# A change to a kernel

A Trainium2 kernel in Tile. Each change is traced through the code before it is run; then its result is given, and at the end why.

## The reference

~~~python
import math
import jax, jax.numpy as jnp
from jax import lax
import numpy as np
D_MODEL = 2048
BATCH = 1
SEQ = 256
DEPTH = 1
CHUNK = 64
Q_BLOCK = 128
EPS = 1e-6
ROPE_THETA = 10000.0
RET_HEADS = 8
RET_QK_DIM = 128
RET_V_DIM = 256
RET_QK_W = RET_HEADS * RET_QK_DIM
RET_V_W = RET_HEADS * RET_V_DIM
MLA_HEADS = 16
Q_LORA = 512
KV_LORA = 512
QK_NOPE = 128
QK_ROPE = 64
V_HEAD = 128
MLA_QK_DIM = QK_NOPE + QK_ROPE
MLA_V_W = MLA_HEADS * V_HEAD
D_FF = 4 * D_MODEL
IN_SPLITS = (RET_QK_W, RET_QK_W, RET_V_W, RET_V_W, Q_LORA, KV_LORA, QK_ROPE, D_MODEL, D_MODEL)
N_IN = sum(IN_SPLITS)
kernel_name = "hybrid_retention_mla_gated_encoder"
def _rmsnorm(x, g):
    x32 = x.astype(jnp.float32)
    y = x32 * lax.rsqrt(jnp.mean(x32 * x32, axis=-1, keepdims=True) + EPS)
    return (y * g.astype(jnp.float32)).astype(x.dtype)
def _rope(t, positions):
    half = t.shape[-1] // 2
    inv = ROPE_THETA ** (-jnp.arange(half, dtype=jnp.float32) / half)
    ang = positions.astype(jnp.float32)[..., None] * inv
    cos = jnp.cos(ang)[:, :, None, :]
    sin = jnp.sin(ang)[:, :, None, :]
    t32 = t.astype(jnp.float32)
    t1, t2 = t32[..., :half], t32[..., half:]
    out = jnp.concatenate([t1 * cos - t2 * sin, t2 * cos + t1 * sin], axis=-1)
    return out.astype(t.dtype)
def _retention(q, k, v):
    B, S, H, dk = q.shape
    dv = v.shape[-1]
    nc = S // CHUNK
    log_gamma = jnp.log(1.0 - 2.0 ** (-5.0 - jnp.arange(H, dtype=jnp.float32)))
    def to_chunks(t):
        return t.reshape(B, nc, CHUNK, H, t.shape[-1]).transpose(1, 0, 3, 2, 4)
    pos = jnp.arange(CHUNK, dtype=jnp.float32)
    lg = log_gamma[:, None]
    intra = jnp.exp(lg[..., None] * jnp.abs(pos[:, None] - pos[None, :]))
    q_dec = jnp.exp(lg * (pos + 1.0))
    k_dec = jnp.exp(lg * (CHUNK - 1.0 - pos))
    c_dec = jnp.exp(log_gamma * CHUNK)
    def step(state, inp):
        qi, ki, vi = inp
        s = jnp.einsum('bhnd,bhmd->bhnm', qi, ki) * intra
        o = (jnp.einsum('bhnm,bhme->bhne', s, vi)
             + jnp.einsum('bhnd,bhde->bhne', qi * q_dec[..., None], state))
        state = state * c_dec[:, None, None] + jnp.einsum(
            'bhmd,bhme->bhde', ki * k_dec[..., None], vi)
        return state, o
    state0 = jnp.zeros((B, H, dk, dv), jnp.float32)
    _, o = lax.scan(step, state0, (to_chunks(q), to_chunks(k), to_chunks(v)))
    return o.transpose(1, 0, 3, 2, 4).reshape(B, S, H, dv)
def _block_causal_attention(q, k, v, scale):
    B, S, H, dqk = q.shape
    nb = S // Q_BLOCK
    qb = q.reshape(B, nb, Q_BLOCK, H, dqk).transpose(1, 0, 2, 3, 4)
    key_chunk = jnp.arange(S) // CHUNK
    def one(args):
        qi, bi = args
        q_chunk = (bi * Q_BLOCK + jnp.arange(Q_BLOCK)) // CHUNK
        mask = key_chunk[None, :] <= q_chunk[:, None]
        s = jnp.einsum('bqhd,bkhd->bhqk', qi, k,
                       preferred_element_type=jnp.float32) * scale
        s = jnp.where(mask, s, -jnp.inf)
        p = jax.nn.softmax(s, axis=-1).astype(v.dtype)
        return jnp.einsum('bhqk,bkhe->bqhe', p, v)
    o = lax.map(one, (qb, jnp.arange(nb)))
    return o.transpose(1, 0, 2, 3, 4).reshape(B, S, H, v.shape[-1])
def _mixer(u, positions, w_in, ret_norm_g, w_ret_o, q_a_norm_g, w_q_b,
           kv_a_norm_g, w_kv_b, w_mla_o, w_out):
    B, S, _ = u.shape
    proj = u @ w_in
    offs = []
    acc = 0
    for w in IN_SPLITS[:-1]:
        acc += w
        offs.append(acc)
    (r_q, r_k, r_v, r_g, c_q, c_kv, k_pe, g_ret, g_mla) = jnp.split(proj, offs, axis=-1)
    rq = _rope(r_q.reshape(B, S, RET_HEADS, RET_QK_DIM), positions).astype(jnp.float32)
    rk = _rope(r_k.reshape(B, S, RET_HEADS, RET_QK_DIM), positions).astype(jnp.float32)
    rk = rk * (RET_QK_DIM ** -0.5)
    rv = r_v.reshape(B, S, RET_HEADS, RET_V_DIM).astype(jnp.float32)
    ry = _retention(rq, rk, rv)
    mu = jnp.mean(ry, axis=-1, keepdims=True)
    var = jnp.mean(jnp.square(ry - mu), axis=-1, keepdims=True)
    ry = ((ry - mu) * lax.rsqrt(var + EPS)).reshape(B, S, RET_V_W) * ret_norm_g.astype(jnp.float32)
    ry = ry.astype(u.dtype) * jax.nn.silu(r_g)
    y_ret = ry @ w_ret_o
    q = (_rmsnorm(c_q, q_a_norm_g) @ w_q_b).reshape(B, S, MLA_HEADS, MLA_QK_DIM)
    q_nope, q_pe = q[..., :QK_NOPE], _rope(q[..., QK_NOPE:], positions)
    kv = (_rmsnorm(c_kv, kv_a_norm_g) @ w_kv_b).reshape(B, S, MLA_HEADS, QK_NOPE + V_HEAD)
    k_nope, v = kv[..., :QK_NOPE], kv[..., QK_NOPE:]
    k_pe = _rope(k_pe.reshape(B, S, 1, QK_ROPE), positions)
    qf = jnp.concatenate([q_nope, q_pe], axis=-1)
    kf = jnp.concatenate([k_nope, jnp.broadcast_to(k_pe, (B, S, MLA_HEADS, QK_ROPE))], axis=-1)
    my = _block_causal_attention(qf, kf, v, MLA_QK_DIM ** -0.5)
    y_mla = my.reshape(B, S, MLA_V_W) @ w_mla_o
    merged = jax.nn.sigmoid(g_ret) * y_ret + jax.nn.sigmoid(g_mla) * y_mla
    return merged @ w_out
def setup_inputs(seed: int = 0) -> dict:
    key = jax.random.key(seed)
    ks = jax.random.split(key, 20)
    f32 = jnp.float32
    def nrm(k, shape, fan_in):
        return jax.random.normal(k, shape, f32) * (fan_in ** -0.5)
    def gain(k, shape):
        return 1.0 + 0.02 * jax.random.normal(k, shape, f32)
    x = jax.random.normal(ks[0], (BATCH, SEQ, D_MODEL), f32)
    start = jax.random.randint(ks[1], (BATCH, 1), 0, 4096, dtype=jnp.int32)
    positions = (start + jnp.arange(SEQ, dtype=jnp.int32)[None, :]).astype(jnp.int32)
    return {
        "x": x,
        "positions": positions,
        "norm_mix_g": gain(ks[2], (DEPTH, D_MODEL)),
        "w_in": nrm(ks[3], (DEPTH, D_MODEL, N_IN), D_MODEL),
        "ret_norm_g": gain(ks[4], (DEPTH, RET_V_W)),
        "w_ret_o": nrm(ks[5], (DEPTH, RET_V_W, D_MODEL), RET_V_W),
        "q_a_norm_g": gain(ks[6], (DEPTH, Q_LORA)),
        "w_q_b": nrm(ks[7], (DEPTH, Q_LORA, MLA_HEADS * MLA_QK_DIM), Q_LORA),
        "kv_a_norm_g": gain(ks[8], (DEPTH, KV_LORA)),
        "w_kv_b": nrm(ks[9], (DEPTH, KV_LORA, MLA_HEADS * (QK_NOPE + V_HEAD)), KV_LORA),
        "w_mla_o": nrm(ks[10], (DEPTH, MLA_V_W, D_MODEL), MLA_V_W),
        "w_out": nrm(ks[11], (DEPTH, D_MODEL, D_MODEL), D_MODEL),
        "norm_mlp_g": gain(ks[12], (DEPTH, D_MODEL)),
        "w_up": nrm(ks[13], (DEPTH, D_MODEL, D_FF), D_MODEL),
        "w_down": nrm(ks[14], (DEPTH, D_FF, D_MODEL), D_FF),
        "norm_f_g": gain(ks[15], (D_MODEL,)),
    }
def reference(x, positions, norm_mix_g, w_in, ret_norm_g, w_ret_o, q_a_norm_g, w_q_b,
              kv_a_norm_g, w_kv_b, w_mla_o, w_out, norm_mlp_g, w_up, w_down, norm_f_g):
    h = x
    for l in range(DEPTH):
        u = _rmsnorm(h, norm_mix_g[l])
        h = h + _mixer(u, positions, w_in[l], ret_norm_g[l], w_ret_o[l], q_a_norm_g[l],
                       w_q_b[l], kv_a_norm_g[l], w_kv_b[l], w_mla_o[l], w_out[l])
        z = _rmsnorm(h, norm_mlp_g[l]) @ w_up[l]
        h = h + jnp.square(jax.nn.relu(z)) @ w_down[l]
    return _rmsnorm(h, norm_f_g)
_drawn_inputs = setup_inputs
def setup_inputs(seed=0):
    import zlib
    import numpy as np
    out = dict(_drawn_inputs(seed))
    spreads = {}
    factors = {'norm_mix_g': 3.887,
     'ret_norm_g': 22.912,
     'q_a_norm_g': 24.533,
     'kv_a_norm_g': 26.908,
     'norm_mlp_g': 12.366,
     'norm_f_g': 20.905}
    for name, (base, spread) in spreads.items():
        noise = np.random.default_rng([zlib.crc32(name.encode()), seed]).standard_normal(out[name].shape)
        drawn = base * np.exp(spread * noise) if base else spread * noise
        out[name] = __import__('jax').numpy.asarray(drawn.astype(out[name].dtype))
    for name, factor in factors.items():
        out[name] = (out[name] * factor).astype(out[name].dtype)
    return out
~~~

## The kernel

This version passes the check below. Parts that the changes do not touch are left out, as marked.

~~~python
import math
from contextlib import ExitStack
import numpy as np
import concourse.bass as bass
import concourse.bacc as bacc
import concourse.tile as tile
from concourse import mybir
from concourse._compat import with_exitstack
from concourse.bass_utils import run_bass_kernel_spmd
F32 = mybir.dt.float32
F32R = mybir.dt.float32r
I32 = mybir.dt.int32
AF = mybir.ActivationFunctionType
ALU = mybir.AluOpType
P = 128
S = 256
D = 2048
KT = D // P
LORA = 512
LT = LORA // P
RH = 8
MH = 16
# ... lines 23 to 29 left out
INV_2PI = float(np.float32(1.0 / (2.0 * math.pi)))
C1 = 6.28125
C2 = float(np.float32(2.0 * math.pi - C1))
C3 = float(np.float32(2.0 * math.pi - C1 - C2))
V_MIX, V_RET, V_QA, V_KV, V_MLP = 0, 16, 32, 36, 40
N_VEC = 56
# ... lines 36 to 51 left out
def _decay():
    lg = np.log(1.0 - 2.0 ** (-5.0 - np.arange(RH)))[None, :, None, None]
# ... lines 54 to 61 left out
    return np.ascontiguousarray(d.reshape(P, RH, 256).astype(np.float32))
@with_exitstack
def block_kernel(ctx: ExitStack, tc: tile.TileContext, A):
    nc = tc.nc
    V, SC, G, PE = nc.vector, nc.scalar, nc.gpsimd, nc.tensor
    act = ctx.enter_context(tc.tile_pool(name="act", bufs=6))
    wp = ctx.enter_context(tc.tile_pool(name="wp", bufs=3))
    cp = ctx.enter_context(tc.tile_pool(name="cp", bufs=1))
    sm = ctx.enter_context(tc.tile_pool(name="sm", bufs=2))
    pmm = ctx.enter_context(tc.tile_pool(name="pmm", bufs=4, space=bass.MemoryType.PSUM))
    pat = ctx.enter_context(tc.tile_pool(name="pat", bufs=4, space=bass.MemoryType.PSUM))
    def big(name, dt=F32, shape=(P, KT, S)):
        return act.tile(list(shape), dt, tag="act16", name=name)
    class Pair:
        def __init__(self, name):
            self.t = [big(f"{name}{i}", F32R, (P, KT // 2, 2, S)) for i in range(2)]
        def both(self, k):
            return self.t[k // 8][:, k % 8].rearrange("p j n -> p (j n)")
        def hi(self, k, sl=slice(None)):
            return self.t[k // 8][:, k % 8, 0, sl]
        def lo(self, k, sl=slice(None)):
            return self.t[k // 8][:, k % 8, 1, sl]
        def span(self, k, n):
            b = self.t[k // 8][:, k % 8 : k % 8 + n]
            return b[:, :, 0], b[:, :, 1]
    class Lora:
        def __init__(self, t):
            self.t = t
        def both(self, k):
            return self.t[:, k].rearrange("p j n -> p (j n)")
        def hi(self, k, sl=slice(None)):
            return self.t[:, k, 0, sl]
        def lo(self, k, sl=slice(None)):
            return self.t[:, k, 1, sl]
    def mmps(name):
        return pmm.tile([P, 512], F32, tag="mm", name=name)
    def atps(name):
        return pat.tile([P, 512], F32, tag="at", name=name)
    uid = [0]
    def weights(src, shape):
        uid[0] += 1
        u = uid[0]
        raw = wp.tile(shape, F32, tag="raw", name=f"wr{u}")
        nc.sync.dma_start(raw, src)
        hi = wp.tile(shape, F32R, tag="hi", name=f"wh{u}")
        SC.copy(hi, raw)
        lo = wp.tile(shape, F32R, tag="lo", name=f"wl{u}")
        V.tensor_tensor(out=lo, in0=raw, in1=hi.bitcast(F32), op=ALU.subtract)
        return hi, lo
    def t_pass1(out, w, x, ks, start):
        for k in ks:
            PE.matmul(out, w[0][:, k], x.both(k), start=start and k == ks[0], stop=False)
    def t_pass2(out, w, x, ks, stop):
        for k in ks:
            PE.matmul(out[:, :S], w[1][:, k], x.hi(k), start=False, stop=stop and k == ks[-1])
    def t_tile(out, w, x, nk=KT):
        t_pass1(out, w, x, range(nk), True)
        t_pass2(out, w, x, range(nk), True)
    def t_unit(out, src, x):
        t_tile(out, weights(src, [P, KT, P]), x)
    def n_tile(out, w, x, t, k0, nk, start, stop):
        ts = slice(t * P, (t + 1) * P)
        for k in range(nk):
            PE.matmul(out, x.hi(k0 + k, ts), w[0][:, k], start=start and k == 0, stop=False)
            PE.matmul(out, x.lo(k0 + k, ts), w[0][:, k], start=False, stop=False)
        for k in range(nk):
            PE.matmul(out, x.hi(k0 + k, ts), w[1][:, k], start=False, stop=stop and k == nk - 1)
    def join(out, ps):
        t = sm.tile([P, S], F32, tag="join", bufs=2, name="join")
        SC.copy(t, ps[:, S:])
        V.tensor_tensor(out=out, in0=ps[:, :S], in1=t, op=ALU.add)
    def joined(ps):
        t = sm.tile([P, S], F32, tag="val", bufs=2, name="val")
        join(t, ps)
        return t
    def split(hi, lo, val, scale=None):
        if scale is None:
            SC.copy(hi, val)
            V.tensor_tensor(out=lo, in0=val, in1=hi.bitcast(F32), op=ALU.subtract)
        else:
            SC.activation(hi, val, AF.Copy, scale=scale)
# ... lines 143 to 152 stand in the diff
    for j in range(2):
        raw = wp.tile([P, KT, P], F32, tag="raw", name=f"fr{j}")
# ... lines 155 to 162 stand in the diff
        for k in range(k0, k1):
            split(x.hi(k), x.lo(k), xT[:, k], scale=vec[:, V_MIX + k : V_MIX + k + 1])
        for raw, hi, lo, ps in first:
            split(hi[:, ks], lo[:, ks], raw[:, ks])
# ... lines 167 to 211 stand in the diff
    for j in range(2):
        inv = con[:, C_INV + j : C_INV + j + 1]
        sgn = con[:, C_INV + 2 + j : C_INV + 3 + j]
        ang = ip.tile([P, S], F32, tag="ang", bufs=2, name=f"ang{j}")
        V.tensor_scalar(ang, posf, inv, None, op0=ALU.mult)
        kk = ip.tile([P, S], F32, tag="kk", bufs=2, name=f"kk{j}")
        V.tensor_scalar(kk, ang, INV_2PI, MAGIC, op0=ALU.mult, op1=ALU.add)
        V.tensor_scalar(kk, kk, MAGIC, None, op0=ALU.subtract)
        for cc in (C1, C2, C3):
            V.scalar_tensor_tensor(ang, in0=kk, scalar=-cc, in1=ang, op0=ALU.mult, op1=ALU.add)
        own = ip if j == 0 else cp
        cos = own.tile([P, S], F32, name=f"cos{j}")
        sin = own.tile([P, S], F32, name=f"sin{j}")
        V.scalar_tensor_tensor(kk, in0=ang, scalar=-1.0, in1=ang, op0=ALU.mult, op1=ALU.max)
        SC.activation(sin, ang, AF.Sin, scale=sgn)
        SC.activation(cos, kk, AF.Sin, scale=-1.0, bias=halfpi)
        cosx = cp.tile([P, S], F32, name=f"cosx{j}")
        sinx = cp.tile([P, S], F32, name=f"sinx{j}")
        V.tensor_tensor(out=cosx, in0=cos, in1=rxb, op=ALU.mult)
        V.tensor_tensor(out=sinx, in0=sin, in1=rxb, op=ALU.mult)
        tabs.append((cos, sin, cosx, sinx))
# ... lines 233 to 239 stand in the diff
                out=tmp[d : d + step], in0=ps[s : s + step], in1=sin[s : s + step], op=ALU.mult
            )
        V.tensor_tensor(out=out, in0=ps, in1=cos, op=ALU.mult)
        V.tensor_tensor(out=out, in0=out, in1=tmp, op=ALU.add)
# ... lines 244 to 251 stand in the diff
            rope(qk[:, j, h], ps, tabs[0][2], tabs[0][3], 64)
    rv = big("rv", shape=(P, 2, D))
    for c in range(4):
        pss = [mmps(f"rv{c}{t}") for t in range(2)]
        for kq in range(4):
            w = weights(A["w_rv"][4 * c + kq], [P, 4, 512])
            for t in range(2):
                n_tile(pss[t], w, x, t, 4 * kq, 4, kq == 0, kq == 3)
# ... lines 260 to 276 stand in the diff
            PE.matmul(pS[:, S:384], k[:, P:], q[:, P:], start=True, stop=True)
# ... lines 278 to 283 stand in the diff
            PE.matmul(pO[:, S:], sd[:, P:S], v0, start=True, stop=False)
            PE.matmul(pO[:, S:], sd[:, S:], v1, start=False, stop=True)
            on = rp.tile([P, 2, S], F32, tag="on", bufs=2, name=f"on{h}")
            mv = rp.tile([P, 2, 2], F32, tag="mv", bufs=2, name=f"mv{h}")
            rs = rp.tile([P, 2], F32, tag="rs", bufs=2, name=f"rsd{h}")
            for t in range(2):
                st = rp.tile([P, 6], F32, tag="st", bufs=2, name=f"st{h}{t}")
# ... lines 291 to 297 stand in the diff
                    pO[:, t * S : (t + 1) * S],
                    mv[:, t, 0:1],
                    rs[:, t : t + 1],
# ... lines 301 to 306 stand in the diff
                    o = j * S + t * P
                    PE.transpose(pT[:, o : o + P], on[:, t, j * P : (j + 1) * P], ident)
            for j in range(2):
                e = 2 * h + j
                V.scalar_tensor_tensor(
                    sg[:, j],
                    in0=pT[:, j * S : (j + 1) * S],
                    scalar=vec[:, V_RET + e : V_RET + e + 1],
                    in1=sg[:, j],
                    op0=ALU.mult,
# ... lines 317 to 413 stand in the diff
                w = weights(A["w_qpe"][g // 2], [P, 4, LT, P])
                for i in range(4):
# ... lines 416 to 422 stand in the diff
                for i in range(4):
# ... lines 424 to 451 stand in the diff
    for c in range(4):
        cs = slice(c * 512, (c + 1) * 512)
        pss = [mmps(f"wo{c}{t}") for t in range(2)]
        for kq in range(4):
# ... lines 456 to 488 stand in the diff
        (hi, lo), (dh, dl) = w, hs
        PE.matmul(pd[t][c], dh[:, ts], hi[:, cs], start=i == 0, stop=False)
        PE.matmul(pd[t][c], dh[:, ts], lo[:, cs], start=False, stop=False)
        PE.matmul(pd[t][c], dl[:, ts], hi[:, cs], start=False, stop=i == FT - 1)
    tail = []
    for i in range(FT):
        w = weights(A["w_down"][i], [P, D])
        dh = hp.tile([P, S], F32R, tag="dh", bufs=3, name=f"dh{i}")
        dl = hp.tile([P, S], F32R, tag="dl", bufs=3, name=f"dl{i}")
        split(dh, dl, hid[i // KT][:, i % KT])
        if i < FT - LAST:
            for t in range(2):
                for c in range(4):
                    down(i, t, c, w, (dh, dl))
        else:
            tail.append((i, w, (dh, dl)))
    gf = big("gf", shape=(P, D))
    nc.sync.dma_start(gf, A["norm_f_g"].partition_broadcast(P))
    for t in range(2):
        for c in range(4):
            cs = slice(c * 512, (c + 1) * 512)
            for i, w, hs in tail:
                down(i, t, c, w, hs)
            V.scalar_tensor_tensor(
                hn[:, t, cs], in0=pd[t][c], scalar=rh2[:, t : t + 1], in1=hn[:, t, cs],
                op0=ALU.mult, op1=ALU.add,
            )
            SC.activation(pd[t][c], hn[:, t, cs], AF.Square, accum_out=ssf[:, t, c : c + 1])
            V.tensor_tensor(out=hn[:, t, cs], in0=hn[:, t, cs], in1=gf[:, cs], op=ALU.mult)
        V.reduce_sum(rf[:, t : t + 1], ssf[:, t], axis=mybir.AxisListType.X)
        rms(rf[:, t : t + 1], rf[:, t : t + 1], D, 1)
        for c in range(4):
            cs = slice(c * 512, (c + 1) * 512)
            r = rf[:, t : t + 1]
            if c % 2 == 0:
                V.tensor_scalar(hn[:, t, cs], hn[:, t, cs], r, None, op0=ALU.mult)
            else:
                SC.activation(hn[:, t, cs], hn[:, t, cs], AF.Copy, scale=r)
            nc.sync.dma_start(A["out"][t * P : (t + 1) * P, cs], hn[:, t, cs])
def _t_units(w):
    k, n = w.shape
    return np.ascontiguousarray(w.reshape(k // P, P, n // P, P).transpose(2, 1, 0, 3))
def _n_units(w):
    k, n = w.shape
    u = w.reshape(k // 512, 4, P, n // 512, 512).transpose(3, 0, 2, 1, 4)
    return np.ascontiguousarray(u.reshape(-1, P, 4, 512))
def _cols(v):
    return np.asarray(v).reshape(-1, P).T
def kernel(x, positions, norm_mix_g, w_in, ret_norm_g, w_ret_o, q_a_norm_g, w_q_b,
           kv_a_norm_g, w_kv_b, w_mla_o, w_out, norm_mlp_g, w_up, w_down, norm_f_g):
    x2 = np.ascontiguousarray(np.asarray(x).reshape(S, D))
    w_in = np.asarray(w_in)[0]
    offs = np.cumsum([1024, 1024, 2048, 2048, 512, 512, 64, 2048])
    s_rq, s_rk, s_rv, s_rg, s_cq, s_ckv, s_kpe, s_gret, s_gmla = np.split(w_in, offs, axis=1)
    qb = np.asarray(w_q_b)[0].reshape(LORA, MH, 192)
    kvb = np.asarray(w_kv_b)[0].reshape(LORA, MH, 256)
    def four(w):
        u = _t_units(np.ascontiguousarray(w).reshape(LORA, -1))
        return np.ascontiguousarray(u.reshape(-1, 4, P, LT, P).transpose(0, 2, 1, 3, 4))
    rqk = np.stack([_t_units(s_rq), _t_units(s_rk)], axis=1).reshape(16, P, KT, P)
    ins = {
        "x": x2,
        "xt": np.ascontiguousarray(x2.reshape(S, KT, P).transpose(2, 1, 0)),
        "positions": np.ascontiguousarray(np.asarray(positions).reshape(S)),
        "vec": np.ascontiguousarray(
            np.concatenate(
                [_cols(v) for v in (norm_mix_g, ret_norm_g, q_a_norm_g, kv_a_norm_g, norm_mlp_g)], axis=1
            )
        ),
        "con": _consts(),
        "dec": _decay(),
        "w_rqk": rqk,
        "w_rv": _n_units(s_rv),
        "w_rg": _t_units(s_rg),
        "w_gret": _t_units(s_gret),
        "w_ret_o": _t_units(np.asarray(w_ret_o)[0]),
        "w_cq": _t_units(s_cq),
        "w_ckv": _t_units(s_ckv),
        "w_kpe": _t_units(np.concatenate([s_kpe, s_kpe], axis=1))[0],
        "w_gmla": _t_units(s_gmla),
        "w_qpe": four(qb[:, :, 128:]),
        "w_qn": four(qb[:, :, :128]),
        "w_kn": four(kvb[:, :, :128]),
        "w_v": _n_units(np.ascontiguousarray(kvb[:, :, 128:]).reshape(LORA, D)),
        "w_mla_o": _t_units(np.asarray(w_mla_o)[0]),
        "w_out": _n_units(np.asarray(w_out)[0]),
        "w_up": _t_units(np.asarray(w_up)[0]),
        "w_down": np.ascontiguousarray(np.asarray(w_down)[0].reshape(FT, P, D)),
        "norm_f_g": np.ascontiguousarray(np.asarray(norm_f_g).reshape(D)),
    }
    nc = bacc.Bacc("TRN2", target_bir_lowering=False, num_devices=1)
    A = {
        n: nc.dram_tensor(n, a.shape, mybir.dt.from_np(a.dtype), kind="ExternalInput").ap()
        for n, a in ins.items()
    }
    A["out"] = nc.dram_tensor("out", (S, D), F32, kind="ExternalOutput").ap()
    with tile.TileContext(nc) as tc:
        block_kernel(tc, A)
    res = run_bass_kernel_spmd(nc, [ins], core_ids=[0])
    return np.asarray(res.results[0]["out"]).reshape(1, S, D)
~~~

## The check

Each version is built for the chip and then run in the instruction-level simulator with its race detector on. The run must end, and the outputs must be finite and agree with the reference within bounds. A version can fail by a data race, a semaphore race, a deadlock, NaN or inf, wrong values, a read of memory that it has not written, or a refusal by the build. The simulator fills memory that was never written with NaN and refuses most reads of bytes that still belong to an earlier tile. Tile gives a tile its slot at its first write; tiles of one tag take their slots in the order in which the code first writes them, while other ready work may be reordered; a deadlock over slots is found when the kernel is built. The race detector takes semaphore waits and drains, with what follows from them, as order. Queue order serves between TensorE's matmuls and transposes, except in the row-tile case below; on another engine it does not order a compute instruction's write after an earlier compute instruction's read, whatever the distance. It also counts as data races, when nothing orders them, two engines on one PSUM bank and 32-partition quadrant, reads included; two matmuls from different row tiles of one tiling mode into one bank and quadrant; and two Pool instructions in which different Q7 cores both read or both write the same 16 partitions, the cores being counted from each operand's start partition. A wait on an engine's compute instruction covers its earlier compute instructions. Most reads of SBUF or PSUM bytes last written under another tensor's name are refused, padding included.

## Change 1, to the kernel above

~~~diff
--- before.py
+++ after.py
@@ -143,10 +143,19 @@
             V.scalar_tensor_tensor(
                 lo, in0=val, scalar=scale, in1=hi.bitcast(F32), op0=ALU.mult, op1=ALU.subtract
             )
-    vec = cp.tile([P, N_VEC], F32, name="vec")
-    nc.sync.dma_start(vec, A["vec"])
+    ones = cp.tile([P, P], F32, name="ones")
+    G.memset(ones, 1.0)
+    negh = cp.tile([P, 2], F32, name="negh")
+    G.memset(negh, -0.5)
+    halfpi = cp.tile([P, 1], F32, name="halfpi")
+    G.memset(halfpi, math.pi / 2.0)
+    warm = cp.tile([P, 1], F32, name="warm")
+    SC.activation(warm, halfpi, AF.Copy)
+    rctx = ExitStack()
+    rope_pool = rctx.enter_context(tc.tile_pool(name="rope", bufs=2))
     ictx = ExitStack()
     ip = ictx.enter_context(tc.tile_pool(name="ip", bufs=1))
+    vec = cp.tile([P, N_VEC], F32, name="vec")
     xT = big("xT")
     x = Pair("x")
     first = []
@@ -155,8 +164,10 @@
         hi = wp.tile([P, KT, P], F32R, tag="hi", name=f"fh{j}")
         lo = wp.tile([P, KT, P], F32R, tag="lo", name=f"fl{j}")
         first.append((raw, hi, lo, mmps(f"first{j}")))
-    for k0, k1 in ((0, 2), (2, 4), (4, 8), (8, 12), (12, 16)):
+    for k0, k1 in ((0, 1), (1, 2), (2, 4), (4, 8), (8, 12), (12, 16)):
         ks = slice(k0, k1)
+        if k0 == 0:
+            nc.sync.dma_start(vec, A["vec"])
         nc.sync.dma_start(xT[:, ks], A["xt"][:, ks])
         for j, (raw, hi, lo, ps) in enumerate(first):
             nc.sync.dma_start(raw[:, ks], A["w_rqk"][j, :, ks])
@@ -167,45 +178,41 @@
         for raw, hi, lo, ps in first:
             t_pass1(ps, (hi, lo), x, range(k0, k1), k0 == 0)
             t_pass2(ps, (hi, lo), x, range(k0, k1), k1 == KT)
-    ones = cp.tile([P, P], F32, name="ones")
-    G.memset(ones, 1.0)
-    negh = cp.tile([P, 2], F32, name="negh")
-    G.memset(negh, -0.5)
-    halfpi = cp.tile([P, 1], F32, name="halfpi")
-    G.memset(halfpi, math.pi / 2.0)
+    for q in range(4):
+        c = xT[:, 4 * q : 4 * q + 4]
+        G.tensor_tensor(out=c, in0=c, in1=c, op=ALU.mult)
+    qk1 = [mmps("qk10"), mmps("qk11")]
+    t_unit(qk1[0], A["w_rqk"][2], x)
+    for n in (8, 4, 2, 1):
+        V.tensor_tensor(out=xT[:, :n], in0=xT[:, :n], in1=xT[:, n : 2 * n], op=ALU.add)
     con = cp.tile([P, N_CONST], F32, name="con")
     nc.sync.dma_start(con, A["con"])
     posi = ip.tile([P, S], I32, name="posi")
     nc.sync.dma_start(posi, A["positions"].partition_broadcast(P))
     ident = con[:, C_ID : C_ID + P]
     mask = con[:, C_MASK : C_MASK + 384]
-    for q in range(4):
-        c = xT[:, 4 * q : 4 * q + 4]
-        G.tensor_tensor(out=c, in0=c, in1=c, op=ALU.mult)
-    for n in (8, 4, 2, 1):
-        G.tensor_tensor(out=xT[:, :n], in0=xT[:, :n], in1=xT[:, n : 2 * n], op=ALU.add)
     def rms(out, ss, n, width):
         V.tensor_scalar(out, ss, 1.0 / n, EPS, op0=ALU.mult, op1=ALU.add)
         G.tensor_tensor(out=out, in0=out, in1=negh[:, :width], op=ALU.pow)
     def token_rms(sq, n, name):
         pc = atps(f"{name}c")
         for t in range(2):
-            for k, q in enumerate(sq):
-                PE.matmul(
-                    pc[:, t : t + 1], q[:, t * P : (t + 1) * P], ones[:, :1],
-                    start=k == 0, stop=k == len(sq) - 1,
-                )
+            PE.matmul(pc[:, t : t + 1], sq[:, t * P : (t + 1) * P], ones[:, :1], start=True, stop=True)
         r = cp.tile([P, 2], F32, name=f"{name}r")
         rms(r, pc[:, :2], n, 2)
+        rr = rope_pool.tile([P, 2, P], F32, tag="rr", name=f"{name}d")
+        for t in range(2):
+            V.tensor_scalar(rr[:, t], ones, r[:, t : t + 1], None, op0=ALU.mult)
+        return r, rr
+    def token_spread(rr, name):
         pb = atps(f"{name}b")
         for t in range(2):
-            rr = sm.tile([P, P], F32, tag="rr", bufs=1, name=f"{name}{t}")
-            V.tensor_scalar(rr, ones, r[:, t : t + 1], None, op0=ALU.mult)
-            PE.matmul(pb[:, t * P : (t + 1) * P], rr, ident, start=True, stop=True)
-        return r, pb
-    rx, pb = token_rms([xT[:, 0]], D, "rx")
+            PE.matmul(pb[:, t * P : (t + 1) * P], rr[:, t], ident, start=True, stop=True)
+        return pb
+    rx, rr = token_rms(xT[:, 0], D, "rx")
+    t_unit(qk1[1], A["w_rqk"][3], x)
     rxb = cp.tile([P, S], F32, name="rxb")
-    V.tensor_copy(rxb, pb[:, :S])
+    V.tensor_copy(rxb, token_spread(rr, "rx")[:, :S])
     posf = ip.tile([P, S], F32, name="posf")
     V.tensor_copy(posf, posi)
     tabs = []
@@ -233,7 +240,7 @@
     ictx.close()
     def rope(out, ps, cos, sin, step):
         ps = joined(ps)
-        tmp = sm.tile([P, S], F32, tag="rope", bufs=2, name="rope")
+        tmp = rope_pool.tile([P, S], F32, tag="rope", name="rope")
         for d in range(0, P, step):
             s = d + step if (d // step) % 2 == 0 else d - step
             V.tensor_tensor(
@@ -244,8 +251,8 @@
     qk = big("qk", shape=(P, 2, RH, S))
     for h in range(RH):
         for j in range(2):
-            if h == 0:
-                ps = first[j][3]
+            if h < 2:
+                ps = (first[j][3], qk1[j])[h]
             else:
                 ps = mmps(f"qk{h}{j}")
                 t_unit(ps, A["w_rqk"][2 * h + j], x)
@@ -260,17 +267,29 @@
         for t in range(2):
             SC.activation(rv[:, t, c * 512 : (c + 1) * 512], pss[t], AF.Copy, scale=rx[:, t : t + 1])
     ry = Pair("ry")
+    def gate(out, ps):
+        join(out, ps)
+        V.tensor_tensor(out=out, in0=out, in1=rxb, op=ALU.mult)
+        SC.activation(out, out, AF.Sigmoid)
+    def gate_unit(i):
+        pg = mmps(f"gr{i}")
+        t_unit(pg, A["w_gret"][i], x)
+        gate(m1[:, i], pg)
     with tc.tile_pool(name="rp", bufs=1) as rp:
         dec = rp.tile([P, RH, 256], F32, name="dec")
         nc.sync.dma_start(dec, A["dec"])
-        for h in range(RH):
-            sg = rp.tile([P, 2, S], F32, tag="sg", bufs=2, name=f"sg{h}")
-            for j in range(2):
-                pg = mmps(f"rg{h}{j}")
-                t_unit(pg, A["w_rg"][2 * h + j], x)
-                join(sg[:, j], pg)
-                V.tensor_tensor(out=sg[:, j], in0=sg[:, j], in1=rxb, op=ALU.mult)
-            SC.activation(sg, sg, AF.Silu)
+        sgs, sds, ons = {}, {}, {}
+        def ret_gate(u):
+            h, j = divmod(u, 2)
+            if j == 0:
+                sgs[h] = rp.tile([P, 2, S], F32, tag="sg", bufs=2, name=f"sg{h}")
+            pg = mmps(f"rg{u}")
+            t_unit(pg, A["w_rg"][u], x)
+            o = sgs[h][:, j]
+            join(o, pg)
+            V.tensor_tensor(out=o, in0=o, in1=rxb, op=ALU.mult)
+            SC.activation(o, o, AF.Silu)
+        def ret_scores(h):
             q, k = qk[:, 0, h], qk[:, 1, h]
             pS = atps(f"rs{h}")
             PE.matmul(pS[:, :S], k[:, :P], q, start=True, stop=True)
@@ -278,6 +297,9 @@
             sd = rp.tile([P, 384], F32, tag="sd", bufs=2, name=f"sd{h}")
             V.tensor_tensor(out=sd[:, :S], in0=pS[:, :S], in1=dec[:, h], op=ALU.mult)
             V.tensor_tensor(out=sd[:, S:], in0=pS[:, S:384], in1=dec[:, h, :P], op=ALU.mult)
+            sds[h] = sd
+        def ret_values(h):
+            sd = sds.pop(h)
             pO = atps(f"ro{h}")
             v0, v1 = (rv[:, t, h * S : (h + 1) * S] for t in range(2))
             PE.matmul(pO[:, :S], sd[:, :P], v0, start=True, stop=True)
@@ -291,7 +313,7 @@
                 V.bn_stats(st, pO[:, t * S : (t + 1) * S])
                 V.bn_aggr(mv[:, t], st)
             V.tensor_scalar(rs, mv[:, :, 1], EPS, None, op0=ALU.add)
-            G.tensor_tensor(out=rs, in0=rs, in1=negh[:, :2], op=ALU.pow)
+            G.tensor_tensor(out=rs, in0=rs, in1=negh, op=ALU.pow)
             for t in range(2):
                 V.tensor_scalar(
                     on[:, t],
@@ -301,6 +323,9 @@
                     op0=ALU.subtract,
                     op1=ALU.mult,
                 )
+            ons[h] = on
+        def ret_out(h):
+            on, sg = ons.pop(h), sgs.pop(h)
             pT = atps(f"rt{h}")
             for j in range(2):
                 for t in range(2):
@@ -317,97 +342,123 @@
                     op1=ALU.mult,
                 )
             split(*ry.span(2 * h, 2), sg)
-    def gate(out, ps):
-        join(out, ps)
-        V.tensor_tensor(out=out, in0=out, in1=rxb, op=ALU.mult)
-        SC.activation(out, out, AF.Sigmoid)
-    m1 = big("m1")
+        for h in range(RH):
+            ret_gate(2 * h)
+            ret_scores(h)
+            if h:
+                ret_out(h - 1)
+            ret_gate(2 * h + 1)
+            ret_values(h)
+        m1 = big("m1")
+        gate_unit(0)
+        ret_out(RH - 1)
     for i in range(KT):
-        pg, py = mmps(f"gr{i}"), mmps(f"yr{i}")
-        t_unit(pg, A["w_gret"][i], x)
-        gate(m1[:, i], pg)
+        if i:
+            gate_unit(i)
+        py = mmps(f"yr{i}")
         t_unit(py, A["w_ret_o"][i], ry)
         V.tensor_tensor(out=m1[:, i], in0=joined(py), in1=m1[:, i], op=ALU.mult)
     with ExitStack() as mctx:
         cc = big("cc", F32R, shape=(P, 2 * LT, 2, S))
         kpe = cp.tile([P, S], F32, name="kpe")
-        with tc.tile_pool(name="lp", bufs=1) as lp:
-            for s, (w, g) in enumerate((("w_cq", V_QA), ("w_ckv", V_KV))):
-                ct = lp.tile([P, LT, S], F32, tag="ct", bufs=2, name=f"ct{s}")
-                sq = lp.tile([P, LT, S], F32, tag="sq", bufs=1, name=f"sq{s}")
-                for i in range(LT):
-                    pc = mmps(f"c{s}{i}")
-                    t_unit(pc, A[w][i], x)
-                    join(ct[:, i], pc)
-                    V.tensor_tensor(out=ct[:, i], in0=ct[:, i], in1=rxb, op=ALU.mult)
-                    SC.activation(sq[:, i], ct[:, i], AF.Square)
-                _, pb = token_rms([sq[:, k] for k in range(LT)], LORA, f"c{s}")
-                for k in range(LT):
-                    V.tensor_tensor(out=ct[:, k], in0=ct[:, k], in1=pb[:, :S], op=ALU.mult)
-                    o = cc[:, LT * s + k]
-                    split(o[:, 0], o[:, 1], ct[:, k], scale=vec[:, g + k : g + k + 1])
-            pk = mmps("pk")
-            t_unit(pk, A["w_kpe"], x)
-            rope(kpe, pk, tabs[1][2], tabs[1][3], 32)
-        mp = mctx.enter_context(tc.tile_pool(name="mp", bufs=1))
+        lp = ExitStack()
+        lpool = lp.enter_context(tc.tile_pool(name="lp", bufs=1))
+        cts, rrs = [], []
+        def lora_unit(s):
+            ct = lpool.tile([P, LT, S], F32, name=f"ct{s}")
+            sq = lpool.tile([P, LT, S], F32, tag="sq", name=f"sq{s}")
+            for i in range(LT):
+                pc = mmps(f"c{s}{i}")
+                t_unit(pc, A[("w_cq", "w_ckv")[s]][i], x)
+                join(ct[:, i], pc)
+                V.tensor_tensor(out=ct[:, i], in0=ct[:, i], in1=rxb, op=ALU.mult)
+                SC.activation(sq[:, i], ct[:, i], AF.Square)
+            for n in (2, 1):
+                V.tensor_tensor(out=sq[:, :n], in0=sq[:, :n], in1=sq[:, n : 2 * n], op=ALU.add)
+            cts.append((ct, sq))
+        def lora_norm(s):
+            rrs.append(token_rms(cts[s][1][:, 0], LORA, f"c{s}")[1])
+        def lora_split(s):
+            ct = cts[s][0]
+            pb = token_spread(rrs[s], f"c{s}")
+            for k in range(LT):
+                g = (V_QA, V_KV)[s] + k
+                V.tensor_tensor(out=ct[:, k], in0=ct[:, k], in1=pb[:, :S], op=ALU.mult)
+                o = cc[:, LT * s + k]
+                split(o[:, 0], o[:, 1], ct[:, k], scale=vec[:, g : g + 1])
+        lora_unit(0)
+        pk = mmps("pk")
+        t_unit(pk, A["w_kpe"], x)
+        rope(kpe, pk, tabs[1][2], tabs[1][3], 32)
+        lora_norm(0)
+        lora_unit(1)
+        lora_split(0)
         gm = big("gm")
         for i in range(KT):
             pg = mmps(f"gm{i}")
             t_unit(pg, A["w_gmla"][i], x)
             gate(gm[:, i], pg)
+            if i == 0:
+                lora_norm(1)
+            if i == 1:
+                lora_split(1)
+                lp.close()
+                mp = mctx.enter_context(tc.tile_pool(name="mp", bufs=1))
         my = Pair("my")
-        heads = [None] * MH
-        qpes = [None] * 2
-        pend = []
-        def stage1(h):
+        heads, probs, outs = {}, {}, {}
+        def mla_scores(h):
             qn, kn, v, i = heads[h]
-            qpe = qpes[h // 8][:, (h % 8) // 2]
+            qpe = heads[h // 8 * 8, "pe"][:, (h % 8) // 2]
             b = slice(64 * (h % 2), 64 * (h % 2) + 64)
             pS = atps(f"ms{h}")
             PE.matmul(pS[:, :P], qn[:, i, :P], kn[:, i, :P], start=True, stop=False)
             PE.matmul(pS[:, :P], qpe[b, :P], kpe[b, :P], start=False, stop=True)
             PE.matmul(pS[:, P:384], qn[:, i, P:], kn[:, i], start=True, stop=False)
             PE.matmul(pS[:, P:384], qpe[b, P:], kpe[b], start=False, stop=True)
-            pr = mp.tile([P, 384], F32, tag="pr", bufs=2, name=f"pr{h}")
+            pr = mp.tile([P, 384], F32, tag="pr", bufs=3, name=f"pr{h}")
             mx = mp.tile([P, 4], F32, tag="mx", bufs=4, name=f"mx{h}")
-            for j, sl in enumerate((slice(0, P), slice(P, 384))):
-                V.tensor_tensor(out=pr[:, sl], in0=pS[:, sl], in1=mask[:, sl], op=ALU.add)
+            parts = (slice(0, P), slice(P, 384))
+            V.tensor_tensor(out=pr, in0=pS[:, :384], in1=mask, op=ALU.add)
+            for j, sl in enumerate(parts):
                 V.reduce_max(mx[:, j : j + 1], pr[:, sl], axis=mybir.AxisListType.X)
             V.tensor_scalar(mx[:, :2], mx[:, :2], -QK_SCALE, None, op0=ALU.mult)
-            for j, sl in enumerate((slice(0, P), slice(P, 384))):
+            for j, sl in enumerate(parts):
                 SC.activation(
                     pr[:, sl], pr[:, sl], AF.Exp, scale=QK_SCALE, bias=mx[:, j : j + 1],
                     accum_out=mx[:, 2 + j : 3 + j],
                 )
             V.reciprocal(mx[:, 2:], mx[:, 2:])
-            for j, sl in enumerate((slice(0, P), slice(P, 384))):
+            for j, sl in enumerate(parts):
                 V.tensor_scalar(pr[:, sl], pr[:, sl], mx[:, 2 + j : 3 + j], None, op0=ALU.mult)
-            return pr
-        def stage2(h, pr, pm):
-            qn, kn, v, i = heads[h]
+            probs[h] = pr
+        def mla_turn(h):
+            pr = probs[h]
             pT = atps(f"mt{h}")
             for b in range(3):
                 PE.transpose(pT[:, b * P : (b + 1) * P], pr[:, b * P : (b + 1) * P], ident)
             pt = mp.tile([P, 384], F32, tag="pt", bufs=2, name=f"pt{h}")
             SC.copy(pt, pT[:, :384])
+            probs[h] = pt
+        def mla_values(h):
+            qn, kn, v, i = heads[h]
+            pt = probs.pop(h)
+            if h % 2 == 0:
+                outs[h // 2] = atps(f"my{h}")
+            pm = outs[h // 2]
             o = (h % 2) * S
             es = slice(i * P, (i + 1) * P)
             PE.matmul(pm[:, o : o + P], v[:, 0, es], pt[:, :P], start=True, stop=True)
             PE.matmul(pm[:, o + P : o + S], v[:, 0, es], pt[:, P:S], start=True, stop=False)
             PE.matmul(pm[:, o + P : o + S], v[:, 1, es], pt[:, S:], start=False, stop=True)
-        def flush(pend):
-            pm = None
-            for h, pr in pend:
-                if h % 2 == 0:
-                    pm = atps(f"my{h}")
-                stage2(h, pr, pm)
-                if h % 2 == 1:
-                    pv = pm.rearrange("p (j n) -> p j n", j=2)
-                    split(*my.span(h - 1, 2), pv)
+            if h % 2 == 1:
+                pv = outs.pop(h // 2).rearrange("p (j n) -> p j n", j=2)
+                split(*my.span(h - 1, 2), pv)
         cq, ckv = Lora(cc[:, :LT]), Lora(cc[:, LT:])
         set0 = big("set0", shape=(P, 4, 4, S))
         set1 = mp.tile([P, 3, 4, S], F32, name="set1")
-        for g in range(4):
+        mg = Pair("mg")
+        mo = {}
+        def mla_projections(g):
             cur = (set0, set1)[g % 2]
             if g % 2 == 0:
                 qpe = set0[:, 3]
@@ -416,7 +467,8 @@
                     ps = mmps(f"qp{g}{i}")
                     t_tile(ps, (w[0][:, i], w[1][:, i]), cq, LT)
                     rope(qpe[:, i], ps, tabs[1][0], tabs[1][1], 32)
-                qpes[g // 2] = qpe
+                    yield
+                heads[4 * g, "pe"] = qpe
             qn, kn = cur[:, 0], cur[:, 1]
             for dst, src, xx in ((qn, "w_qn", cq), (kn, "w_kn", ckv)):
                 w = weights(A[src][g], [P, 4, LT, P])
@@ -424,28 +476,66 @@
                     ps = mmps(f"{src}{g}{i}")
                     t_tile(ps, (w[0][:, i], w[1][:, i]), xx, LT)
                     join(dst[:, i], ps)
+                    yield
             v = cur[:, 2].rearrange("p (t a) n -> p t (a n)", t=2)
             w = weights(A["w_v"][g], [P, LT, 512])
             for t in range(2):
                 ps = mmps(f"v{g}{t}")
                 n_tile(ps, w, ckv, t, 0, LT, True, True)
                 V.tensor_copy(v[:, t], ps)
+                yield
             for i in range(4):
                 heads[4 * g + i] = (qn, kn, v, i)
-            for h2 in range(2):
-                pend = [(h, stage1(h)) for h in (4 * g + 2 * h2, 4 * g + 2 * h2 + 1)]
-                flush(pend)
-        mg = Pair("mg")
+        def mla_out_begin():
+            for i in range(3):
+                mo[i] = mmps(f"mo{i}"), weights(A["w_mla_o"][i], [P, KT, P])
+                for k in range(0, 12, 4):
+                    t_pass1(*mo[i], my, range(k, k + 4), k == 0)
+                    t_pass2(*mo[i], my, range(k, k + 4), False)
+                    yield
+        def mla_attention(g):
+            plan = {}
+            for i in range(4):
+                for slot, fn in ((2 * i, mla_scores), (2 * i + 4, mla_turn), (2 * i + 6, mla_values)):
+                    plan.setdefault(slot, []).append((fn, 4 * g + i))
+            for slot in range(max(plan) + 1):
+                for fn, h in plan.get(slot, ()):
+                    fn(h)
+                yield
+        def interleave(a, b):
+            for _ in a:
+                next(b, None)
+            for _ in b:
+                pass
+        for g in range(4):
+            interleave(mla_projections(g), mla_attention(g - 1) if g else iter(()))
+        interleave(mla_out_begin(), mla_attention(3))
         for i in range(KT):
-            pm = mmps(f"mo{i}")
-            t_unit(pm, A["w_mla_o"][i], my)
+            if i in mo:
+                t_pass1(*mo[i], my, range(12, KT), False)
+                t_pass2(*mo[i], my, range(12, KT), True)
+                pm = mo[i][0]
+            else:
+                pm = mmps(f"mo{i}")
+                t_unit(pm, A["w_mla_o"][i], my)
             t = joined(pm)
             V.tensor_tensor(out=t, in0=t, in1=gm[:, i], op=ALU.mult)
             V.tensor_tensor(out=t, in0=t, in1=m1[:, i], op=ALU.add)
             split(mg.hi(i), mg.lo(i), t)
+    rctx.close()
     hn = big("hn", shape=(P, 2, D))
     nc.sync.dma_start(hn, A["x"].rearrange("(t p) d -> p t d", p=P))
     hT = Pair("hT")
+    def mlp_turn(c):
+        for jj in range(2):
+            pT = atps(f"ht{c}{jj}")
+            for j in range(2):
+                kt = 4 * c + 2 * jj + j
+                for t in range(2):
+                    o = j * S + t * P
+                    PE.transpose(pT[:, o : o + P], hn[:, t, kt * P : (kt + 1) * P], ident)
+                g = vec[:, V_MLP + kt : V_MLP + kt + 1]
+                split(hT.hi(kt), hT.lo(kt), pT[:, j * S : (j + 1) * S], scale=g)
     hp = ctx.enter_context(tc.tile_pool(name="hp", bufs=1))
     ssh = cp.tile([P, 2, 4], F32, name="ssh")
     rh2 = cp.tile([P, 2], F32, name="rh2")
@@ -456,33 +546,37 @@
             w = weights(A["w_out"][4 * c + kq], [P, 4, 512])
             for t in range(2):
                 n_tile(pss[t], w, mg, t, 4 * kq, 4, kq == 0, kq == 3)
+            if kq == 0 and c:
+                mlp_turn(c - 1)
         for t in range(2):
             V.tensor_tensor(out=hn[:, t, cs], in0=pss[t], in1=hn[:, t, cs], op=ALU.add)
             SC.activation(pss[t], hn[:, t, cs], AF.Square, accum_out=ssh[:, t, c : c + 1])
-        for jj in range(2):
-            pT = atps(f"ht{c}{jj}")
-            for j in range(2):
-                kt = 4 * c + 2 * jj + j
-                for t in range(2):
-                    o = j * S + t * P
-                    PE.transpose(pT[:, o : o + P], hn[:, t, kt * P : (kt + 1) * P], ident)
-                g = vec[:, V_MLP + kt : V_MLP + kt + 1]
-                split(hT.hi(kt), hT.lo(kt), pT[:, j * S : (j + 1) * S], scale=g)
     for t in range(2):
         V.reduce_sum(rh2[:, t : t + 1], ssh[:, t], axis=mybir.AxisListType.X)
     V.tensor_scalar(rh2, rh2, 1.0 / D, EPS, op0=ALU.mult, op1=ALU.add)
     V.reciprocal(rh2, rh2)
+    up = {}
+    for i in range(2):
+        up[i] = mmps(f"z{i}"), weights(A["w_up"][i], [P, KT, P])
+        t_pass1(*up[i], hT, range(12), True)
+        if i == 0:
+            mlp_turn(3)
     hid = [big(f"hid{i}") for i in range(3)]
     hid.append(hp.tile([P, KT, S], F32, name="hid3"))
     for i in range(FT):
-        pz = mmps(f"z{i}")
-        t_unit(pz, A["w_up"][i], hT)
+        if i in up:
+            pz = up[i][0]
+            t_pass1(*up[i], hT, range(12, KT), False)
+            t_pass2(*up[i], hT, range(KT), True)
+        else:
+            pz = mmps(f"z{i}")
+            t_unit(pz, A["w_up"][i], hT)
         z = joined(pz)
         V.scalar_tensor_tensor(hid[i // KT][:, i % KT], in0=z, scalar=0.0, in1=z, op0=ALU.max, op1=ALU.mult)
     pd = [[(mmps if t == 0 else atps)(f"dn{t}{c}") for c in range(4)] for t in range(2)]
     ssf = cp.tile([P, 2, 4], F32, name="ssf")
     rf = cp.tile([P, 2], F32, name="rf")
-    LAST = 3
+    LAST = 2
     def down(i, t, c, w, hs):
         ts = slice(t * P, (t + 1) * P)
         cs = slice(c * 512, (c + 1) * 512)
~~~

### Trace

1. The hunks in order:
 - Constants move ahead of the first loop; new `warm`; new pool `rope`, opened before `ip`.
 - First loop split `(0,1),(1,2),...`; `vec` DMA placed inside it.
 - xT squares stay on Pool, their tree sum goes to Vector; `qk1` adds two "mm" tiles; `token_rms`/`token_spread` split, with `rr` now [P,2,P].
 - `rope` temporary moves pool; `h < 2` reads ready PSUM tiles.
 - Retention cut into `ret_gate/scores/values/out`; `m1` first written inside `rp`.
 - Lora cut into unit/norm/split; `lp` closed and `mp` opened inside the gm loop.
 - MLA becomes interleaved generators over `set0`, `set1`; `pr` gets bufs=3.
 - `mla_out_begin` holds three "mm" tiles; the output loop finishes them.
 - `rctx.close()`; `mlp_turn` delayed by one c; `up` starts two units early; `LAST` becomes 2.

2. First loop. Trip (0,1) starts each PSUM tile at k=0; later trips pass `start=False`; `k1 == KT` gives the stop at k=15. `vec` is written by DMA before the first `split(... scale=vec[...])`. `warm` reads `halfpi`, already memset, and nothing reads `warm`. Closed.

3. The sum on Vector: n=8 adds xT[8:16] into [0:8], then 4, 2, 1, so `xT[:, 0]` is the total. The output coincides exactly with in0 and is disjoint from in1, and both operands are in SBUF from partition 0. In `token_rms` the t=1 matmul with `start=True` lands in the same bank as t=0; the Trainium skill's PSUM page says such a start clears bits, not data, and column 0 is already a finished one-matmul group. Closed.

4. "mm" slots: first0, first1, qk10, qk11 fill four. Nothing else in that tag is written until `rope` at h=0 drains `first[0][3]`. The tables need only pat tiles and `rxb`. Weights: two first sets plus qk10 use three slots; qk11 reuses the first, whose readers are already issued. No cycle.

5. Act slots (six): xT, x0, x1, qk, rv, ry0; ry1 takes xT's. m1 is first written by `gate_unit(0)`, after `ret_scores(7)` has made qk's last read, so it takes that slot. cc takes rv's, gm and one later tile take ry's, and the x slots go free after the gm loop: m1, cc, gm, set0, my0, my1 are six. mg0 and mg1 are first written after the interleaves, when cc and set0 are done. hn, hT and hid follow: hn + hT0 + hT1 + three hid = 6. No cycle.

6. Space, taking `con` as 516 words (its constant lines are left out): act 98304 + wp 73728 + cp about 11328 + sm 4096 + rope 4096 = 191552. mp adds pr 4608, pt 3072, mx 128, set1 12288 = 20096, total 211648. rp adds about 19648, total 211200. After `rctx.close()` hp adds 22528: 209984. On the same count the kernel before the change reached 172032 + 11296 + 6656 + 22528 = 212512 and was accepted. Every new peak is lower. Pool nesting: rope outside ip, then rp, then lp closed before mp opens, mp closed before rope. Closed.

7. Default tags: do `ct0` and `ct1` share one bufs=1 slot? The unchanged `cosx = cp.tile(..., name=f"cosx{j}")` keeps both tables live through `tabs` in a bufs=1 pool, so distinct names have distinct slots. `sq` has one slot: sq1 is first written in `lora_unit(1)`, after `lora_norm(0)` has read sq0. Closed.

8. Retention rotation. At h: gate(2h), scores(h), out(h-1), gate(2h+1), values(h). sg, bufs=2: h and h-1 live; h-2 was consumed in the previous trip. `on` h is written after out(h-1) is issued. Last trip h=7, then `gate_unit(0)`, then `ret_out(7)` inside `rp`. Order is sound.

9. Attention slots. Head i has scores at 2i, turn at 2i+4, values at 2i+6. Slot 6 runs values(0), turn(1), scores(3), so pt needs two and pr at most three. pm is held from values of an even head to values of the next one; four pat banks suffice.

10. Which bytes does the interleaving expose? K, Q and V alternate: `cur = (set0, set1)[g % 2]`, so proj(1) writes set1 while attention(0) reads set0, and proj(2) writes set0[:, 0:3] while attention(1) reads set1. That part is safe.

11. The rope part does not alternate: `if g % 2 == 0: qpe = set0[:, 3]`. Both g=0 and g=2 write the same bytes, and the reader is `qpe = heads[h // 8 * 8, "pe"][:, (h % 8) // 2]`. Heads 4 to 7 (attention(1)) use key (0,"pe"), which is set0[:, 3] as filled at g=0. The loop runs `interleave(mla_projections(2), mla_attention(1))`. Does proj(2) overwrite before those reads?

12. By hand; each trip advances a, then b one slot:
 - trip 1: `rope(qpe[:, 0], ...)` from `w_qpe[1]`; slot 0: scores(4) reads qpe[2], still old, correct.
 - trip 2: writes qpe[1]; slot 1 empty.
 - trip 3: writes qpe[2], now heads 12 and 13; slot 2: scores(5) reads qpe[2], rows 64:128, which hold head 13's rotated query.
 - trip 4: writes qpe[3], heads 14 and 15; slot 3 empty.
 - trip 5: first qn of set0; slot 4: scores(6) reads qpe[3], head 14's.
 - trip 7: slot 6: scores(7) reads qpe[3], head 15's.
 The yield inside the qpe loop is what places the writes first. Before the change every stage1 of g=1 was issued before g=2's projections.

13. Would a tool object first? Write and read go through one tile, so Tile orders the read after the new write by program order: no race, no slot wait, no foreign tile. The bytes are written and finite. Only values are wrong.

14. Size of the error: q has scale near 24.5, k_nope near 27, k_pe near 3.9. Scaled logits from the nope part are about √128·24.5·27/13.9 ≈ 540, from the rope part about 8·24.5·3.9/13.9 ≈ 55. Replacing the rope part moves logits by roughly 78 in a near one-hot softmax, so a noticeable share of rows of three heads picks another key and takes a wholly different v. That passes through `w_mla_o`, the gate, `w_out` and the squared ReLU; far above fp32-level rounding.

15. Remaining places. proj(3) is odd and leaves qpe alone under attention(2); attention(3) runs beside `mla_out_begin`, which reads only my k 0 to 11, finished by attention(2). It holds three mm banks and three weight sets, and attention(3) needs neither. The output loop completes k 12 to 15 with `start=False` and one lo pass over them. `mlp_turn(0..2)` precede `range(12)` of `up`, and turn(3) precedes k 12 to 15. `mask` added over 384 columns at once matches the two former parts.

16. Weighing: build, slots, space and ordering close in steps 2 to 9. The one fault is step 12, fixed by program order and so certain on every schedule: heads 5, 6 and 7 are scored with the rope queries of heads 13, 14 and 15. The forecast is a run that ends with finite but wrong outputs.

Verdict before the run: it gives wrong values (chance of passing: 4 in 100).

### Result

The version gave wrong values.

~~~text
output 0 (1, 256, 2048): relative error 1.231e-01 (under 2e-2 is asked for); farthest at (0, 15, 1265): 12.020581245422363 for -12.614624977111816
~~~

## Trying a fix

Step 12 found it. The message's relative error of 1.231e-01 on finite output fits heads 5, 6 and 7 scored with overwritten rope queries in set0[:, 3]. The repair can issue those writes after scores(7); a second buffer would cost 4096 more bytes against step 6's tight total.

~~~diff
--- before.py
+++ after.py
@@ -461,13 +461,4 @@
         def mla_projections(g):
             cur = (set0, set1)[g % 2]
-            if g % 2 == 0:
-                qpe = set0[:, 3]
-                w = weights(A["w_qpe"][g // 2], [P, 4, LT, P])
-                for i in range(4):
-                    ps = mmps(f"qp{g}{i}")
-                    t_tile(ps, (w[0][:, i], w[1][:, i]), cq, LT)
-                    rope(qpe[:, i], ps, tabs[1][0], tabs[1][1], 32)
-                    yield
-                heads[4 * g, "pe"] = qpe
             qn, kn = cur[:, 0], cur[:, 1]
             for dst, src, xx in ((qn, "w_qn", cq), (kn, "w_kn", ckv)):
@@ -485,4 +476,13 @@
                 V.tensor_copy(v[:, t], ps)
                 yield
+            if g % 2 == 0:
+                qpe = set0[:, 3]
+                w = weights(A["w_qpe"][g // 2], [P, 4, LT, P])
+                for i in range(4):
+                    ps = mmps(f"qp{g}{i}")
+                    t_tile(ps, (w[0][:, i], w[1][:, i]), cq, LT)
+                    rope(qpe[:, i], ps, tabs[1][0], tabs[1][1], 32)
+                    yield
+                heads[4 * g, "pe"] = qpe
             for i in range(4):
                 heads[4 * g + i] = (qn, kn, v, i)
~~~

The qn, kn and v parts yield 4 + 4 + 2 = 10 times, so slots 0 to 9 of attention(1) are issued before the first new rope write. The last read, scores(7), is in slot 6. Heads 8 to 15 start after projections(2) end. Tile sizes, tags and weight sets stay as they were, and the 14 yields still cover 13 slots. The remaining risk is a second value fault hidden by the first. Chance of passing: 93 in 100.

The patched version passed the check.

The run confirms that heads 5, 6 and 7 need only their own rope queries for the check to pass. The patched version was not run on a chip. The patch cures the fault: it moves the refill behind `mla_scores(7)` in code order and keeps the interleave. It gives up only running the four rope units beside slots 0 to 3; at g=2 the first three now fall beside slots 10 to 12. No other printed place needs mending.

## Why change 1 failed

The rule is code order: Tile takes read-after-write dependencies from the order in which the code is traced, so a reader traced after a refill gets the new bytes and no race or stale tile is reported. Before the change, `stage1` of heads 4 to 7 had already been issued when g=2 refilled the same tile. A chip would compute the same wrong scores, since the program itself asks for them.

The trace in hindsight. Steps 11 and 12 decided it, and their trip and slot count recounts correctly. One sentence of step 12 is false: "The yield inside the qpe loop is what places the writes first." `interleave` advances the projections before each attention slot, which places the writes first; without that yield all four slices would be rewritten before slot 0, and head 4 would be wrong too.

Step 9, "pt needs two": false; slot 6 issues `mla_values(0)` before `mla_turn(1)`, and slot 8 `mla_values(1)` before `mla_turn(2)`, so one pt is live at a time.

Step 4, "The tables need only pat tiles and `rxb`": false; they also read `posf`, `con` and `halfpi`. None of these is an "mm" tile, so the finding about slots stands.

Step 6 rested on left-out lines for the width of `con`. Step 14 was an estimate; the failing run settles that the damage exceeds the bound. The patched version bears out what steps 2 to 9 conclude on build, slots, space and order under this checker.

To carry over. When a change interleaves the next group's producer with the previous group's consumer, list every buffer the producer refills and check that each either alternates at the period of the interleave or is refilled after the consumer's last read in code order. A buffer that serves two groups and is refilled while the second group still reads it is overwritten in program order, with no race to report it.
